# A change to a kernel

A Trainium2 kernel in Tile. Each change is traced through the code before it is run; then its result is given, and at the end why.

## The inputs

From the reference program:

~~~python
D_MODEL = 1024
BATCH = 1
SEQ = 512
DEPTH = 1
PLE_DIM = 256
RET_HEADS = 4
RET_QK_DIM = 256
RET_V_DIM = 512
RET_CHUNK = 128
MLA_HEADS = 8
MLA_NOPE_DIM = 128
MLA_ROPE_DIM = 64
MLA_QK_DIM = MLA_NOPE_DIM + MLA_ROPE_DIM
MLA_V_DIM = 128
MLA_Q_LORA = 384
MLA_KV_LORA = 256
ATTN_BLOCK = 128
D_FF = 4 * D_MODEL
ROPE_BASE = 10000.0
RMS_EPS = 1e-6
RET_QK_W = RET_HEADS * RET_QK_DIM
RET_V_W = RET_HEADS * RET_V_DIM
MLA_V_W = MLA_HEADS * MLA_V_DIM
IN_SIZES = (RET_QK_W, RET_QK_W, RET_V_W, RET_V_W, MLA_Q_LORA, MLA_KV_LORA, MLA_ROPE_DIM, D_MODEL, D_MODEL)
IN_WIDTH = sum(IN_SIZES)
kernel_name = "hybrid_retention_mla_gated_block"
_drawn_inputs = setup_inputs
def setup_inputs(seed: int = 0) -> dict:
    key = jax.random.key(seed)
    ks = jax.random.split(key, 24)
    def dense(k, shape, fan_in):
        return jax.random.normal(k, shape, jnp.float32) * (fan_in ** -0.5)
    def gain(k, n):
        return 1.0 + 0.05 * jax.random.normal(k, (DEPTH, n), jnp.float32)
    x = jax.random.normal(ks[0], (BATCH, SEQ, D_MODEL), jnp.float32)
    p = jax.random.normal(ks[1], (DEPTH, BATCH, SEQ, PLE_DIM), jnp.float32)
    offset = jax.random.randint(ks[2], (BATCH, 1), 0, 1024, dtype=jnp.int32)
    positions = offset + jnp.arange(SEQ, dtype=jnp.int32)[None, :]
    return {
        "x": x,
        "p": p,
        "positions": positions,
        "norm_mix": gain(ks[3], D_MODEL),
        "w_in": dense(ks[4], (DEPTH, D_MODEL, IN_WIDTH), D_MODEL),
        "ret_norm": gain(ks[5], RET_V_W),
        "q_lat_norm": gain(ks[6], MLA_Q_LORA),
        "kv_lat_norm": gain(ks[7], MLA_KV_LORA),
        "w_uq": dense(ks[8], (DEPTH, MLA_Q_LORA, MLA_HEADS * MLA_QK_DIM), MLA_Q_LORA),
        "w_ukv": dense(ks[9], (DEPTH, MLA_KV_LORA, MLA_HEADS * (MLA_NOPE_DIM + MLA_V_DIM)), MLA_KV_LORA),
        "q_norm": gain(ks[10], MLA_QK_DIM),
        "k_norm": gain(ks[11], MLA_QK_DIM),
        "w_br": dense(ks[12], (DEPTH, RET_V_W, D_MODEL), RET_V_W),
        "w_bm": dense(ks[13], (DEPTH, MLA_V_W, D_MODEL), MLA_V_W),
        "w_o": dense(ks[14], (DEPTH, D_MODEL, D_MODEL), D_MODEL),
        "norm_mlp": gain(ks[15], D_MODEL),
        "w_up": dense(ks[16], (DEPTH, D_MODEL, D_FF), D_MODEL),
        "w_down": dense(ks[17], (DEPTH, D_FF, D_MODEL), D_FF),
        "norm_ple": gain(ks[18], D_MODEL),
        "w_ple_gate": dense(ks[19], (DEPTH, D_MODEL, D_MODEL), D_MODEL),
        "w_ple": dense(ks[20], (DEPTH, PLE_DIM, D_MODEL), PLE_DIM),
    }
def setup_inputs(seed=0):
    import zlib
    import numpy as np
    out = dict(_drawn_inputs(seed))
    spreads = {}
    factors = {'ret_norm': 14.997,
     'q_lat_norm': 8.0,
     'kv_lat_norm': 8.0,
     'q_norm': 8.0,
     'k_norm': 8.0,
     'norm_ple': 61.116,
     'norm_mlp': 3.755}
    for name, (base, spread) in spreads.items():
        noise = np.random.default_rng([zlib.crc32(name.encode()), seed]).standard_normal(out[name].shape)
        drawn = base * np.exp(spread * noise) if base else spread * noise
        out[name] = __import__('jax').numpy.asarray(drawn.astype(out[name].dtype))
    for name, factor in factors.items():
        out[name] = (out[name] * factor).astype(out[name].dtype)
    return out
~~~

## The kernel

This version passes the check below.

~~~python
from contextlib import ExitStack
import numpy as np
import concourse.bass as bass
import concourse.tile as tile
from concourse import mybir
from concourse._compat import with_exitstack
F32 = mybir.dt.float32
F32R = mybir.dt.float32r
I32 = mybir.dt.int32
AF = mybir.ActivationFunctionType
ALU = mybir.AluOpType
AX = mybir.AxisListType
P = 128
S = 512
D = 1024
RH, RQK, RV = 4, 256, 512
MH, NOPE, ROPE, VD = 8, 128, 64, 128
QL, KVL = 384, 256
QKD = NOPE + ROPE
DFF = 4096
EPS = 1e-6
O_RQ, O_RK, O_RV, O_RG, O_CQ, O_CKV, O_KR, O_GR, O_GM = 0, 1024, 2048, 4096, 6144, 6528, 6784, 6848, 7872
G_MIX, G_RET, G_QL, G_KVL, G_QN, G_QA, G_QB, G_KN, G_KR, G_MLP, G_PLE, G_N = (
    0, 8, 24, 27, 29, 30, 31, 32, 33, 34, 42, 50)
C_ID, C_MASK, C_IND, C_INVR, C_INVM, C_SGN, C_N = 0, 128, 256, 260, 261, 262, 263
NDYN, NW, NRAW, AHEAD = 63, 3, 3, 1
def _tiles(w, rows, cols):
    m = w[rows][:, cols]
    nk = m.shape[0] // P
    return m.reshape(nk, P, m.shape[1]).transpose(1, 0, 2).reshape(P, nk * m.shape[1])
def _rng(a, n):
    return np.arange(a, a + n)
def chunk_specs():
    spec = {}
    def add(key, name, rows, cols):
        spec[key] = (len(rows) // P * len(cols), lambda w: _tiles(w[name], rows, cols))
    half = ROPE // 2
    cat = np.concatenate
    kr = cat([_rng(O_KR, half), _rng(O_KR + half, half), _rng(O_KR + half, half), _rng(O_KR, half)])
    first = cat([_rng(O_CKV, KVL), kr])
    full = _rng(0, D)
    for k in range(8):
        add(("a1", k), "w_in", _rng(k * P, P), first)
    for n in range(3):
        add(("cq", n), "w_in", full, _rng(O_CQ + n * P, P))
    for h in range(MH):
        spec["kq", h] = (2 * P + 3 * P, lambda w, h=h: cat([
            _tiles(w["w_ukv"], _rng(0, KVL), _rng(h * 256, P)), _tiles(w["w_uq"], _rng(0, QL), _rng(h * QKD, P))], axis=1))
    for p in range(4):
        add(("v", p), "w_ukv", _rng(0, KVL), cat([_rng(h * 256 + P, P) for h in (2 * p, 2 * p + 1)]))
    for gq in range(2):
        ac = cat([_rng((4 * gq + i) * QKD + NOPE, half) for i in range(4)])
        add(("qr", gq), "w_uq", _rng(0, QL), cat([ac, ac + half]))
    for n in range(8):
        add(("gr", n), "w_in", full, _rng(O_GR + n * P, P))
        for k in range(2):
            add(("gm", n, k), "w_in", _rng(k * S, S), _rng(O_GM + n * P, P))
        for key, name in (("bm", "w_bm"), ("o", "w_o"), ("pg", "w_ple_gate")):
            add((key, n), name, full, _rng(n * P, P))
    for h in range(RH):
        for key, o in (("rq", O_RQ), ("rk", O_RK)):
            for n in range(2):
                if h:
                    add((key, h, n), "w_in", full, _rng(o + h * RQK + n * P, P))
                else:
                    for k in range(2):
                        add((key, h, n, k), "w_in", _rng(k * S, S), _rng(o + h * RQK + n * P, P))
        for k in range(4):
            add(("rv", h, k), "w_in", _rng(2 * k * P, 2 * P), _rng(O_RV + h * RV, RV))
            add(("rg", h, k), "w_in", full, _rng(O_RG + h * RV + k * P, P))
            add(("br", h, k), "w_br", _rng(h * RV, RV), _rng(2 * k * P, 2 * P))
    for gg in range(2):
        for n in range(16):
            add(("up", gg, n), "w_up", full, _rng((16 * gg + n) * P, P))
        for n in range(8):
            for k in range(2):
                add(("dn", gg, n, k), "w_down", _rng((16 * gg + 8 * k) * P, D), _rng(n * P, P))
    for n in range(2):
        add(("ple", n), "w_ple", _rng(0, 256), _rng(4 * n * P, 4 * P))
    return spec
def constants():
    c = np.zeros((P, C_N), np.float32)
    c[:, C_ID:C_ID + P] = np.eye(P)
    c[:, C_MASK:C_MASK + P] = np.where(np.tril(np.ones((P, P))) > 0, 0.0, -1e30)
    for i in range(4):
        c[32 * i:32 * i + 32, C_IND + i] = 1.0
    c[:, C_INVR] = 10000.0 ** (-np.arange(128, dtype=np.float64) / 128)
    c[:, C_INVM] = np.tile(10000.0 ** (-np.arange(32, dtype=np.float64) / 32), 4)
    c[64:96, C_SGN] = -1.0
    c[96:128, C_SGN] = 1.0
    log_g = np.log1p(-np.exp2(-5.0 - np.arange(RH)))
    diff = (np.arange(640) - 128)[None, :] - np.arange(P)[:, None]
    dec = np.where(diff >= 0, np.exp(np.maximum(diff, 0)[None] * log_g[:, None, None]), 0.0) * RQK ** -0.5
    return c, dec.astype(np.float32)
@with_exitstack
def trunk_layer(ctx: ExitStack, tc: tile.TileContext, xT, pT, pos, gains, const, decay, wstream, outT):
    nc = tc.nc
    cpool = ctx.enter_context(tc.tile_pool(name="cpool", bufs=1))
    dyn = ctx.enter_context(tc.tile_pool(name="dyn", bufs=NDYN))
    wpool = ctx.enter_context(tc.tile_pool(name="wpool", bufs=NW))
    small = ctx.enter_context(tc.tile_pool(name="small", bufs=3))
    psum = ctx.enter_context(tc.tile_pool(name="psum", bufs=8, space=bass.MemoryType.PSUM))
    TT, STT, TS = nc.vector.tensor_tensor, nc.vector.scalar_tensor_tensor, nc.vector.tensor_scalar
    ACT = nc.scalar.activation
    def MM(*a, **k):
        return tc.keep_in_program_order(nc.tensor.matmul(*a, **k))
    def T(name, dtype=F32):
        return dyn.tile([P, S], dtype, tag="t", name=name)
    def B(name):
        return psum.tile([P, S], F32, tag="ps", name=name)
    def sm(name, m=4, keep=False):
        return small.tile([P, m], F32, tag=name if keep else f"s_{name}", name=name, bufs=1 if keep else 2)
    cst = cpool.tile([P, C_N], F32, tag="cst", name="cst")
    gn = cpool.tile([P, G_N], F32, tag="gn", name="gn")
    ones = cpool.tile([P, 32], F32, tag="ones", name="ones")
    maskr = cpool.tile([P, 3 * P], F32R, tag="maskr", name="maskr")
    identr = cpool.tile([P, P], F32R, tag="identr", name="identr")
    ath = cpool.tile([P, 1408], F32R, tag="ath", name="ath")
    atl = cpool.tile([P, 1408], F32R, tag="atl", name="atl")
    ident = cst[:, C_ID:C_ID + P]
    def g(col):
        return gn[:, col:col + 1]
    def at(j):
        o, n = ((640, 512), (256, 384), (1152, 256), (0, 256))[j]
        return ath[:, o:o + n], atl[:, o:o + n]
    spec = chunk_specs()
    offset, o = {}, 0
    for key, (width, _) in spec.items():
        offset[key] = o
        o += P * width
    steps, wt = [], {}
    def step(key, fn, *args):
        steps.append((key, fn, args))
    def load_chunk(key):
        width, o = spec[key][0], offset[key]
        nm = "_".join(str(x) for x in key)
        raw = wpool.tile([P, width], F32, tag="wraw", name="wr_" + nm, padded_shape=[P, 1024], bufs=NRAW)
        nc.sync.dma_start(raw, wstream[o:o + P * width].rearrange("(p c) -> p c", p=P))
        hi = wpool.tile([P, width], F32R, tag="whi", name="wh_" + nm, padded_shape=[P, 1024])
        lo = wpool.tile([P, width], F32R, tag="wlo", name="wl_" + nm, padded_shape=[P, 1024])
        ACT(hi, raw, AF.Copy)
        TT(lo, raw, hi.bitcast(F32), op=ALU.subtract)
        wt[key] = (hi, lo)
    def run_steps():
        order = list(dict.fromkeys(k for k, _, _ in steps if k is not None))
        assert set(order) == set(spec), set(order) ^ set(spec)
        rank = {k: i for i, k in enumerate(order)}
        loaded = len(wt)
        for key, fn, args in steps:
            if key is not None:
                while loaded < min(len(order), rank[key] + 1 + AHEAD):
                    load_chunk(order[loaded])
                    loaded += 1
                fn(wt[key], *args)
            else:
                fn(*args)
    def mm3(ps, stat, mov, first, last):
        (sh, sl), (mh, ml) = stat, mov
        MM(ps, sl, mh, start=first, stop=False)
        MM(ps, sh, ml, start=False, stop=False)
        MM(ps, sh, mh, start=False, stop=last)
    def cut(pair, a, n=P):
        return pair[0][:, a:a + n], pair[1][:, a:a + n]
    def split(src, name, scale=None, hi=None, lo=None):
        hi = T(name + "h", F32R) if hi is None else hi
        lo = T(name + "l", F32R) if lo is None else lo
        if scale is None:
            ACT(hi, src, AF.Copy)
            TT(lo, src, hi.bitcast(F32), op=ALU.subtract)
        else:
            ACT(hi, src, AF.Copy, scale=scale)
            STT(lo, src, scale, hi.bitcast(F32), op0=ALU.mult, op1=ALU.subtract)
        return hi, lo
    def proj(ps, acts, w, base=0, stride=P, k0=0, k1=None):
        n = len(acts)
        for k in range(k0, n if k1 is None else k1):
            mm3(ps, cut(w, base + (k - k0) * stride), acts[k], k == 0, k == n - 1)
        return ps
    def rsqrt(y, a, m):
        t = sm(f"nt{m}", m)
        TS(y.bitcast(I32), a.bitcast(I32), 1, None, op0=ALU.logical_shift_right)
        TS(y.bitcast(I32), y.bitcast(I32), -1, 0x5F3759DF, op0=ALU.mult, op1=ALU.add)
        for _ in range(3):
            TT(t, y, y, op=ALU.mult)
            STT(t, t, -0.5, a, op0=ALU.mult, op1=ALU.mult)
            STT(y, t, 1.5, y, op0=ALU.add, op1=ALU.mult)
    def stats(st, sq, rows=P, mov=None, first=True, last=True):
        mov = ones[0:rows, 0:1] if mov is None else mov
        for b in range(4):
            MM(st[:, b], sq[0:rows, b * P:b * P + P], mov, start=first and b == 0, stop=last and b == 3,
               skip_group_check=True)
    def blocks(ps, c):
        return ps[:, 0:4 * c].rearrange("p (b c) -> p b c", c=c)
    def bcast(ps, col):
        for b in range(4):
            MM(ps[:, b * P:b * P + P], col(b).to_broadcast((P, P)), ident, is_transpose=True, start=b == 0,
               stop=b == 3, skip_group_check=True)
        return ps
    V = {}
    nc.scalar.dma_start(gn, gains)
    posi = dyn.tile([P, S], I32, tag="t", name="posi")
    nc.gpsimd.dma_start(cst, const)
    nc.gpsimd.dma_start(posi, pos.partition_broadcast(P))
    xs, xg = [], []
    for k in range(8):
        t = T(f"x{k}")
        nc.sync.dma_start(t, xT[:, k])
        xs.append(t)
        if k < 3:
            load_chunk(("a1", k))
            xg.append(split(t, f"xg{k}", g(G_MIX + k)))
    nc.vector.memset(ones, 1.0)
    nc.vector.memset(ath[:, 0:P].bitcast(F32), 0.0)
    nc.vector.memset(atl[:, 0:P].bitcast(F32), 0.0)
    nc.vector.memset(maskr.bitcast(F32), 0.0)
    def first_products(w, k):
        if k == 0:
            V["pA"] = [B(f"pA{n}") for n in range(3)]
        if k >= 3:
            xg.append(split(xs[k], f"xg{k}", g(G_MIX + k)))
        for n in range(3):
            mm3(V["pA"][n], cut(w, n * P), xg[k], k == 0, k == 7)
        ACT(xs[k], xs[k], AF.Square)
        if k:
            TT(xs[0], xs[0], xs[k], op=ALU.add)
    def latent_kv():
        V["ckv"] = [split(V["pA"][n], f"ckv{n}", g(G_KVL + n)) for n in range(2)]
        sq = [T(f"sqkv{n}") for n in range(2)]
        for n in range(2):
            ACT(sq[n], V["pA"][n], AF.Square)
        sqk, kz = T("sqkr"), T("kz")
        ACT(sqk[0:ROPE], V["pA"][2][0:ROPE], AF.Square)
        ACT(kz, V["pA"][2], AF.Copy, scale=g(G_KR))
        TT(sq[0], sq[0], sq[1], op=ALU.add)
        V.update(sqkv=sq[0], sqkr=sqk, kz=kz)
    def latent_q(w, n):
        ps = proj(B(f"pcq{n}"), xg, w)
        V.setdefault("cq", []).append(split(ps, f"cq{n}", g(G_QL + n)))
        sq = T(f"sqcq{n}")
        ACT(sq, ps, AF.Square)
        if n:
            TT(V["sqcq"], V["sqcq"], sq, op=ALU.add)
        else:
            V["sqcq"] = sq
    def mean_rsqrt(name, st, n):
        a, r = sm(name + "a"), sm(name, keep=True)
        TS(a, st.rearrange("p b c -> p (b c)"), 1.0 / n, EPS, op0=ALU.mult, op1=ALU.add)
        rsqrt(r, a, 4)
        return r, a
    def x_stats():
        st = blocks(B("stx"), 1)
        stats(st, xs[0])
        V["rx"], _ = mean_rsqrt("rx", st, D)
        V["rx2"] = sm("rx2", keep=True)
        TT(V["rx2"], V["rx"], V["rx"], op=ALU.mult)
    def kv_stats():
        rx, rx2 = V["rx"], V["rx2"]
        pr = bcast(B("prx"), lambda b: rx[:, b:b + 1])
        V["rbc"] = T("rbc")
        ACT(V["rbc"], pr, AF.Copy)
        ps = B("stkv")
        st = blocks(ps, 2)
        stats(st[:, :, 0:1], V["sqkv"], last=False)
        stats(st[:, :, 1:2], V["sqkr"], ROPE, first=False)
        akv, rkv, rho = sm("akv"), sm("rkv"), sm("rho", keep=True)
        TT(akv, st[:, :, 0], rx2, op=ALU.mult)
        TS(akv, akv, 1.0 / KVL, EPS, op0=ALU.mult, op1=ALU.add)
        rsqrt(rkv, akv, 4)
        TT(rho, akv, rkv, op=ALU.mult)
        TT(rkv, rkv, rx, op=ALU.mult)
        V["f2"], V["f1"] = (sm(n, 16, keep=True).rearrange("p (b c) -> p b c", c=4) for n in ("f2", "f1"))
        V["skr"] = sm("skr", keep=True)
        for i in range(2):
            TT(V["f2"][:, :, i], rkv, rkv, op=ALU.mult)
            nc.vector.tensor_copy(V["f1"][:, :, i], rkv)
        TT(V["skr"], st[:, :, 1], rx2, op=ALU.mult)
        V["rho"] = rho
    def q_stats():
        st = blocks(B("stcq"), 1)
        stats(st, V["sqcq"])
        acq, rcq = sm("acq"), sm("rcq")
        TT(acq, st[:, :, 0], V["rx2"], op=ALU.mult)
        TS(acq, acq, 1.0 / QL, EPS, op0=ALU.mult, op1=ALU.add)
        rsqrt(rcq, acq, 4)
        TT(rcq, rcq, V["rx"], op=ALU.mult)
        for i in (2, 3):
            TT(V["f2"][:, :, i], rcq, rcq, op=ALU.mult)
            TS(V["f1"][:, :, i], rcq, QKD ** -0.5, None, op0=ALU.mult)
    def trig(name, posf, inv):
        ang, kf, c_, s_ = T(name + "a"), T(name + "k"), T(name + "c"), T(name + "s")
        TS(ang, posf, inv, None, op0=ALU.mult)
        TS(kf, ang, 1.0 / (2 * np.pi), 12582912.0, op0=ALU.mult, op1=ALU.add)
        TS(kf, kf, 12582912.0, None, op0=ALU.subtract)
        rest = 2 * np.pi
        for bits in (7, 7, 7, 0):
            e = np.floor(np.log2(rest))
            part = float(np.float32(rest))
            if bits:
                part = float(np.floor(rest / 2.0 ** (e - bits + 1)) * 2.0 ** (e - bits + 1))
            STT(ang, kf, -part, ang, op0=ALU.mult, op1=ALU.add)
            rest -= part
        TS(ang, ang, 3.1415925, -3.1415925, op0=ALU.min, op1=ALU.max)
        return ang, c_, s_
    def mask_parts():
        ACT(maskr[:, P:2 * P], cst[:, C_MASK:C_MASK + P], AF.Copy)
        ACT(identr, ident, AF.Copy)
    def sincos(ang, c_, s_):
        tc.keep_in_program_order(ACT(s_, ang, AF.Sin))
        tc.keep_in_program_order(ACT(c_, ang, AF.Sin, scale=0.5))
        ACT(c_, c_, AF.Square)
        TS(c_, c_, -2.0, 1.0, op0=ALU.mult, op1=ALU.add)
        return c_, s_
    def angles():
        posf = T("posf")
        nc.vector.tensor_copy(posf, posi)
        V["posf"] = posf
        V["am"] = trig("tm", posf, cst[:, C_INVM:C_INVM + 1])
    def tables():
        V["cm"], V["sn"] = sincos(*V["am"])
    def ret_angles():
        V["ar"] = trig("tr", V["posf"], cst[:, C_INVR:C_INVR + 1])
    def ret_sincos():
        V["cr"], V["sr"] = sincos(*V["ar"])
    def ret_tables():
        for key in ("cr", "sr"):
            TT(V[key], V[key], V["rbc"], op=ALU.mult)
    def rotary_key():
        prh = bcast(B("prho"), lambda b: V["rho"][:, b:b + 1])
        t1, t2, kr, kz = T("t1"), T("t2"), T("krot"), V["kz"]
        TT(t1[0:64], kz[0:64], V["cm"][0:64], op=ALU.mult)
        STT(t2[0:64], kz[64:128], cst[64:128, C_SGN:C_SGN + 1], V["sn"][64:128], op0=ALU.mult, op1=ALU.mult)
        TT(t1[0:64], t1[0:64], t2[0:64], op=ALU.add)
        TT(kr[0:64], t1[0:64], prh[0:64], op=ALU.mult)
        TT(kr[64:128], t1[0:64], prh[0:64], op=ALU.mult)
        V["kp"] = split(kr, "kp")
    H = [dict() for _ in range(MH)]
    zm, mo = [None] * 8, [None] * MH
    def kq_head(w, h):
        for key, acts, base, gain in (("k", V["ckv"], 0, G_KN), ("q", V["cq"], 2 * P, G_QN)):
            ps = proj(B(f"p{key}{h}"), acts, w, base)
            H[h][key] = split(ps, f"{key}{h}", g(gain))
            H[h]["sq" + key] = T(f"sq{key}{h}")
            ACT(H[h]["sq" + key], ps, AF.Square)
    def value_pair(w, p):
        v = []
        for bb in range(2):
            ps = B(f"pv{p}{bb}")
            hi, lo = T(f"v{p}{bb}h", F32R), T(f"v{p}{bb}l", F32R)
            for i in range(2):
                b = 2 * bb + i
                for k in range(2):
                    c = slice(i * 256, i * 256 + 256)
                    mm3(ps[:, c], cut(V["ckv"][k], b * P), cut(w, k * 256, 256), k == 0, k == 1)
            for i in range(2):
                b = 2 * bb + i
                c = slice(i * 256, i * 256 + 256)
                v.append(split(ps[:, c], None, V["f1"][:, b, 0:1], hi=hi[:, c], lo=lo[:, c]))
        H[2 * p]["v"] = [cut(x, 0) for x in v]
        H[2 * p + 1]["v"] = [cut(x, P) for x in v]
    def query_rotary(w, gq):
        cm, sn = V["cm"], V["sn"]
        pa = proj(B(f"pqa{gq}"), V["cq"], w, 0, 2 * P)
        pb = proj(B(f"pqb{gq}"), V["cq"], w, P, 2 * P)
        sa, sb = T(f"sa{gq}"), T(f"sb{gq}")
        ACT(sa, pa, AF.Square)
        ACT(sb, pb, AF.Square)
        o1, o2, t1, t2 = T(f"o1{gq}"), T(f"o2{gq}"), T(f"qt1{gq}"), T(f"qt2{gq}")
        STT(o1, pa, g(G_QA), cm, op0=ALU.mult, op1=ALU.mult)
        STT(t2, pa, g(G_QA), sn, op0=ALU.mult, op1=ALU.mult)
        STT(t1, pb, g(G_QB), sn, op0=ALU.mult, op1=ALU.mult)
        STT(o2, pb, g(G_QB), cm, op0=ALU.mult, op1=ALU.mult)
        TT(o1, o1, t1, op=ALU.subtract)
        TT(o2, o2, t2, op=ALU.add)
        TT(sa, sa, sb, op=ALU.add)
        h1, l1 = split(o1, f"qr1{gq}")
        h2, l2 = split(o2, f"qr2{gq}")
        for i in range(4):
            t = dyn.tile([P, S], F32R, tag="qp", name=f"qp{gq}{i}", bufs=6)
            for j, srct in enumerate((h1, h2, l1, l2)):
                nc.sync.dma_start(t[32 * j:32 * j + 32].bitcast(F32), srct[32 * i:32 * i + 32].bitcast(F32))
            H[4 * gq + i]["qp"] = t
        V["sa"] = sa
    def rotary_stats(gq):
        st = blocks(B(f"sqr{gq}"), 4)
        stats(st, V["sa"], mov=cst[:, C_IND:C_IND + 4])
        for i in range(2):
            ad = sm(f"ad{i}", 16).rearrange("p (b c) -> p b c", c=4)
            for c in range(2):
                nc.vector.tensor_copy(ad[:, :, c], V["skr"])
            TT(ad[:, :, 2:4], st[:, :, 2 * i:2 * i + 2], V["f2"][:, :, 2:4], op=ALU.mult)
            V["ad", 2 * gq + i] = ad
    def pair_sums(p):
        ps = B(f"sums{p}")
        for i, (h, key) in enumerate(((2 * p, "sqk"), (2 * p + 1, "sqk"), (2 * p, "sqq"), (2 * p + 1, "sqq"))):
            MM(ps[32 * i:32 * i + 32], ones, H[h][key], start=True, stop=True, tile_position=(0, 32 * i),
               skip_group_check=True)
        V["sums", p] = T(f"sums{p}")
        ACT(V["sums", p], ps, AF.Copy)
    def pair_stats(p):
        sums, ps = V["sums", p], B(f"st{p}")
        for b in range(4):
            MM(ps[:, b * P:b * P + P], sums[:, b * P:b * P + P], ident, is_transpose=True, start=b == 0, stop=b == 3,
               skip_group_check=True)
        st = ps.rearrange("p (b c r) -> p b c r", b=4, r=32)[:, :, :, 0]
        a, r, nsc = sm("ha", 16), sm("hr", 16), sm("nsc", 8)
        ab, rb = (t.rearrange("p (b c) -> p b c", c=4) for t in (a, r))
        nb = nsc.rearrange("p (b c) -> p b c", c=2)
        TT(ab, st, V["f2"], op=ALU.mult)
        TT(ab, ab, V["ad", p], op=ALU.add)
        TS(a, a, 1.0 / QKD, EPS, op0=ALU.mult, op1=ALU.add)
        rsqrt(r, a, 16)
        TT(rb, rb, V["f1"], op=ALU.mult)
        TS(nb, rb[:, :, 2:4], -1.0, None, op0=ALU.mult)
        for i in range(2):
            H[2 * p + i].update(rk=rb[:, :, i:i + 1], rq=rb[:, :, 2 + i:3 + i], nsc=nb[:, :, i])
    def head_factor(h):
        d = H[h]
        pb = bcast(B(f"pbk{h}"), lambda b: d["rk"][:, b])
        d["kf"] = T(f"kf{h}")
        ACT(d["kf"], pb, AF.Copy)
    def scores(h):
        d = H[h]
        (qh, ql), (kh, kl), (kph, kpl), qp = d["q"], d["k"], V["kp"], d["qp"]
        pr = wpool.tile([P, 1280], F32, tag="prob", name=f"p{h}", bufs=2)
        mx, ng, sums, rs = sm("mx"), sm("ng"), sm("sums"), sm("rs")
        cols = []
        for b in range(4):
            N, used = max(256, (b + 1) * P), (b + 1) * P
            bs = slice(b * P, b * P + P)
            ps = B(f"sc{h}{b}")
            MM(ps[:, 0:N], ql[:, bs], kh[:, 0:N], start=True, stop=False)
            MM(ps[:, 0:N], qh[:, bs], kl[:, 0:N], start=False, stop=False)
            MM(ps[:, 0:N], qp[:, bs], kpl[:, 0:N], start=False, stop=False)
            MM(ps[:, 0:N], qp[:, bs], kph[:, 0:N], start=False, stop=False)
            MM(ps[:, 0:N], qh[:, bs], kh[:, 0:N], start=False, stop=False)
            if b:
                MM(ps[:, N - 256:N], identr, maskr[:, 0:256], start=False, stop=True)
            else:
                MM(ps[:, 0:256], identr, maskr[:, P:P + 256], start=False, stop=True)
            o = b * (b + 1) // 2 * P
            p = pr[:, o:o + used]
            nc.vector.tensor_tensor_reduce(out=p, in0=ps[:, 0:used], in1=d["kf"][:, 0:used], scale=1.0, scalar=-3e38,
                                           op0=ALU.mult, op1=ALU.max, accum_out=mx[:, b:b + 1])
            cols.append(p)
        for b0, b1 in ((0, 2), (2, 4)):
            TT(ng[:, b0:b1], mx[:, b0:b1], d["nsc"][:, b0:b1], op=ALU.mult)
            for b in range(b0, b1):
                ACT(cols[b], cols[b], AF.Exp, bias=ng[:, b:b + 1], scale=d["rq"][:, b], accum_out=sums[:, b:b + 1])
            nc.vector.reciprocal(rs[:, b0:b1], sums[:, b0:b1])
            for b in range(b0, b1):
                TS(cols[b], cols[b], rs[:, b:b + 1], None, op0=ALU.mult)
        d["p"] = cols
    def transposes(h):
        pr = H[h]["p"]
        for nm, js, dst in (("a", (3, 1), 128), ("b", (0,), 640), ("c", (2,), 1152)):
            ps = B(f"pt{h}{nm}")
            o = 0
            for j in js:
                for b in range(j, 4):
                    MM(ps[:, o:o + P], pr[b][:, j * P:j * P + P], ident, is_transpose=True, start=o == 0,
                       stop=j == js[-1] and b == 3, skip_group_check=True)
                    o += P
            split(ps[:, 0:o], None, hi=ath[:, dst:dst + o], lo=atl[:, dst:dst + o])
    def attend(h):
        ps = B(f"mo{h}")
        for j in range(4):
            N = max(256, (4 - j) * P)
            mm3(ps[:, S - N:S], H[h]["v"][j], at(j), j == 0, j == 3)
        mo[h] = T(f"mo{h}")
        ACT(mo[h], ps, AF.Copy)
    gate_ps = {}
    def gate_m(w, n, half):
        if half == 0:
            gate_ps[n] = B(f"gm{n}")
        proj(gate_ps[n], xg, w, k0=4 * half, k1=4 * half + 4)
        if half == 1:
            zm[n] = T(f"zm{n}")
            TT(zm[n], gate_ps[n], V["rbc"], op=ALU.mult)
    def mo_split(h):
        mo[h] = split(mo[h], f"mos{h}")
    def branch_m(w, n):
        ps = proj(B(f"bm{n}"), mo, w)
        tc.keep_in_program_order(ACT(zm[n], zm[n], AF.Sigmoid))
        TT(zm[n], zm[n], ps, op=ALU.mult)
    ret, sgr, mixed = [None] * 8, [None] * 8, [None] * 8
    R = [dict(rog=[None] * 4, og=[]) for _ in range(RH)]
    def ret_qk(w, h, key, n, half=None):
        d = R[h]
        if half is None:
            ps = proj(B(f"{key}{h}{n}"), xg, w)
        else:
            if half == 0:
                d["half"] = B(f"{key}{h}{n}")
            ps = proj(d["half"], xg, w, k0=4 * half, k1=4 * half + 4)
            if half == 0:
                return
        a, b = T(f"{key}a{h}{n}"), T(f"{key}b{h}{n}")
        TT(a, ps, V["cr"] if n == 0 else V["sr"], op=ALU.mult)
        TT(b, ps, V["sr"] if n == 0 else V["cr"], op=ALU.mult)
        if n == 0:
            d[key] = (a, b)
        else:
            a0, b0 = d[key]
            TT(a0, a0, a, op=ALU.subtract)
            TT(b0, b0, b, op=ALU.add)
            d[key] = (split(a0, f"{key}x{h}"), split(b0, f"{key}y{h}"))
    def ret_v(w, h, kk):
        d = R[h]
        if kk == 0:
            d["pv"] = [B(f"rv{h}{b}") for b in range(4)]
        for k in range(2):
            for b in range(4):
                mm3(d["pv"][b], cut(xg[2 * kk + k], b * P), cut(w, k * 512, 512), kk + k == 0, kk == 3 and k == 1)
        if kk == 3:
            d["v"] = [split(d["pv"][b], f"rv{h}{b}", V["rx"][:, b:b + 1]) for b in range(4)]
    def ret_scores(h):
        d = R[h]
        dec = cpool.tile([P, 640], F32, tag="dec", name=f"dec{h}")
        tc.keep_in_program_order(nc.sync.dma_start(dec, decay[h]))
        for j in range(4):
            N = max(256, (4 - j) * P)
            ps = B(f"rs{h}{j}")
            for c in range(2):
                mm3(ps[:, 0:N], cut(d["rk"][c], j * P), cut(d["rq"][c], S - N, N), c == 0, c == 1)
            s32 = T(f"s{h}{j}")
            d0 = P + S - N - j * P
            TT(s32[:, 0:N], ps[:, 0:N], dec[:, d0:d0 + N], op=ALU.mult)
            split(s32[:, 0:N], None, hi=at(j)[0], lo=at(j)[1])
    def ret_attend(h):
        d = R[h]
        for m in range(4):
            ps = B(f"ro{h}{m}")
            for j in range(4):
                N = max(256, (4 - j) * P)
                mm3(ps[:, S - N:S], cut(d["v"][j], m * P), at(j), j == 0, j == 3)
            t, sq = T(f"og{h}{m}"), T(f"sqo{h}{m}")
            ACT(t, ps, AF.Copy, scale=g(G_RET + 4 * h + m))
            d["og"].append(t)
            ACT(sq, ps, AF.Square)
            if m:
                TT(d["sq"], d["sq"], sq, op=ALU.add)
            else:
                d["sq"] = sq
    def ret_stats(h):
        st = blocks(B(f"so{h}"), 1)
        stats(st, R[h]["sq"])
        R[h]["r"], _ = mean_rsqrt(f"ro{h}", st, RV)
    def ret_factor(h):
        r = R[h]["r"]
        R[h]["bc"] = bcast(B(f"pbo{h}"), lambda b: r[:, b:b + 1])
        for m in range(4):
            TT(R[h]["og"][m], R[h]["og"][m], R[h]["bc"], op=ALU.mult)
    def ret_gate(w, h, m):
        ps = proj(B(f"rg{h}{m}"), xg, w)
        z, sg = T(f"z{h}{m}"), T(f"sg{h}{m}")
        TT(z, ps, V["rbc"], op=ALU.mult)
        tc.keep_in_program_order(ACT(sg, z, AF.Sigmoid))
        TT(z, z, sg, op=ALU.mult)
        R[h]["rog"][m] = z
    def ret_gated(h):
        d = R[h]
        for m in range(4):
            TT(d["og"][m], d["og"][m], d["rog"][m], op=ALU.mult)
            d["rog"][m] = split(d["og"][m], f"rog{h}{m}")
    def branch_r(w, h, half):
        for i in range(2):
            n = 2 * half + i
            ps = proj(B(f"br{h}{n}"), R[h]["rog"], w, i * P, 2 * P)
            if h == 0:
                ret[n] = T(f"ret{n}")
                ACT(ret[n], ps, AF.Copy)
            else:
                TT(ret[n], ret[n], ps, op=ALU.add)
    def gate_r(w, n):
        ps = proj(B(f"gr{n}"), xg, w)
        sgr[n] = T(f"gr{n}")
        TT(sgr[n], ps, V["rbc"], op=ALU.mult)
        ACT(sgr[n], sgr[n], AF.Sigmoid)
    def mix(n):
        TT(ret[n], ret[n], sgr[n], op=ALU.mult)
        TT(ret[n], ret[n], zm[n], op=ALU.add)
        mixed[n] = split(ret[n], f"mix{n}")
    x2, x2g, x3g, pw = [], [], [], []
    f = [[], []]
    def square_sum(key, t, name):
        sq = T(name)
        ACT(sq, t, AF.Square)
        if key in V:
            TT(V[key], V[key], sq, op=ALU.add)
        else:
            V[key] = sq
    def out_proj(w, n):
        t = T(f"xr{n}")
        nc.sync.dma_start(t, xT[:, n])
        ps = proj(B(f"wo{n}"), mixed, w)
        TT(t, t, ps, op=ALU.add)
        x2.append(t)
        x2g.append(split(t, f"x2g{n}", g(G_MLP + n)))
        square_sum("sq2", t, f"sq2{n}")
    def token_stats(name, key):
        st = blocks(B("st" + name), 1)
        stats(st, V[key])
        V["r" + name], _ = mean_rsqrt("r" + name, st, D)
    def token_factor(name):
        pb = bcast(B("pb" + name), lambda b: V["r" + name][:, b:b + 1])
        V["bc" + name] = T("bc" + name)
        ACT(V["bc" + name], pb, AF.Copy)
    up_ps = {}
    def up(w, gg, n):
        up_ps[gg, n] = proj(B(f"up{gg}{n}"), x2g, w)
    def up_out(gg, n):
        u = T(f"u{gg}{n}")
        STT(u, up_ps[gg, n], 0.0, V["bcx2"], op0=ALU.max, op1=ALU.mult)
        ACT(u, u, AF.Square)
        f[gg].append(split(u, f"f{gg}{n}"))
    def down(w, gg, n, k2):
        if k2 == 0:
            V["dn"] = B(f"dn{gg}{n}")
        ps = V["dn"]
        for k in range(8):
            mm3(ps, cut(w, k * P), f[gg][8 * k2 + k], k2 + k == 0, k2 == 1 and k == 7)
        if k2 == 1:
            TT(x2[n], x2[n], ps, op=ALU.add)
            if gg == 1:
                x3g.append(split(x2[n], f"x3g{n}", g(G_PLE + n)))
                square_sum("sq3", x2[n], f"sq3{n}")
    def ple_in():
        V["pp"] = []
        for k in range(2):
            t = T(f"p{k}")
            nc.sync.dma_start(t, pT[:, k])
            V["pp"].append(split(t, f"pp{k}"))
    def ple(w, half):
        for i in range(4):
            ps = proj(B(f"pw{half}{i}"), V["pp"], w, i * P, 4 * P)
            t = T(f"pw{half}{i}")
            ACT(t, ps, AF.Copy)
            pw.append(t)
    pg_ps = {}
    def ple_gate(w, n, cuts=1):
        N = S // cuts
        pg_ps[n] = []
        for c in range(cuts):
            ps = B(f"pg{n}{c}")
            for k in range(8):
                mm3(ps[:, 0:N], cut(w, k * P), cut(x3g[k], c * N, N), k == 0, k == 7)
            pg_ps[n].append(ps[:, 0:N])
    def ple_out(n):
        N = S // len(pg_ps[n])
        z = T(f"zg{n}")
        for c, ps in enumerate(pg_ps[n]):
            cs = slice(c * N, c * N + N)
            TT(z[:, cs], ps, V["bcx3"][:, cs], op=ALU.mult)
            ACT(z[:, cs], z[:, cs], AF.Sigmoid)
            TT(z[:, cs], z[:, cs], pw[n][:, cs], op=ALU.mult)
            TT(z[:, cs], z[:, cs], x2[n][:, cs], op=ALU.add)
            nc.sync.dma_start(outT[n * P:n * P + P, cs], z[:, cs])
    fillers = [(("gm", n, half), gate_m, n, half) for n in range(8) for half in range(2)]
    fillers.append((None, ret_tables))
    fillers += [((key, 0, n, half), ret_qk, 0, key, n, half) for key in ("rq", "rk") for n in range(2) for half in range(2)]
    def fill(n=1):
        for _ in range(n):
            if fillers and fillers[0][0] is None:
                step(*fillers.pop(0))
            if fillers:
                step(*fillers.pop(0))
    for k in range(8):
        step(("a1", k), first_products, k)
    step(None, latent_kv)
    step(("cq", 0), latent_q, 0)
    step(None, x_stats)
    step(None, angles)
    step(("cq", 1), latent_q, 1)
    step(None, kv_stats)
    step(None, tables)
    step(("cq", 2), latent_q, 2)
    fill(2)
    step(None, rotary_key)
    step(None, q_stats)
    step(("v", 0), value_pair, 0)
    step(("qr", 0), query_rotary, 0)
    step(("kq", 0), kq_head, 0)
    step(None, mask_parts)
    step(("kq", 1), kq_head, 1)
    step(None, rotary_stats, 0)
    fill(1)
    step(None, pair_sums, 0)
    step(None, ret_angles)
    fill(1)
    step(None, pair_stats, 0)
    step(None, ret_sincos)
    fill(2)
    step(None, head_factor, 0)
    step(None, head_factor, 1)
    for h in range(MH):
        p, more = h // 2, h + 2 < MH
        step(None, scores, h)
        if h % 2 == 0:
            if more:
                step(("kq", h + 2), kq_head, h + 2)
            else:
                fill(2)
            if h:
                step(None, attend, h - 1)
            if more:
                step(("kq", h + 3), kq_head, h + 3)
            else:
                fill(1)
            if h == 2:
                step(("qr", 1), query_rotary, 1)
            step(None, transposes, h)
            if h == 2:
                step(None, rotary_stats, 1)
            fill(1)
        else:
            if more:
                step(None, pair_sums, p + 1)
                step(("v", p + 1), value_pair, p + 1)
                step(None, pair_stats, p + 1)
            else:
                fill(1)
            step(None, attend, h - 1)
            fill(1)
            step(None, transposes, h)
            if more:
                step(None, head_factor, h + 1)
                step(None, head_factor, h + 2)
            fill(1)
        for i in range(3 if h >= 6 else 0):
            step(None, mo_split, 3 * (h - 6) + i)
    fill(1)
    step(None, attend, MH - 1)
    step(None, mo_split, MH - 2)
    fill(len(fillers))
    step(None, mo_split, MH - 1)
    for n in range(8):
        step(("bm", n), branch_m, n)
    for h in range(RH):
        for key in ("rq", "rk"):
            for n in range(2 if h else 0):
                step((key, h, n), ret_qk, h, key, n)
        for k in range(4):
            step(("rv", h, k), ret_v, h, k)
        step(None, ret_scores, h)
        gates = [(("rg", h, m), ret_gate, h, m) for m in range(4)]
        if h == 0:
            for _ in range(2):
                step(*gates.pop(0))
        else:
            for k in range(4):
                step(("br", h - 1, k), branch_r, h - 1, k)
        step(None, ret_attend, h)
        step(*gates.pop(0))
        step(None, ret_stats, h)
        step(*gates.pop(0))
        step(None, ret_factor, h)
        for gt in gates:
            step(*gt)
        step(None, ret_gated, h)
    for n in range(3):
        step(("gr", n), gate_r, n)
    for k in range(4):
        step(("br", RH - 1, k), branch_r, RH - 1, k)
        step(None, mix, 2 * k)
        for n in (2 * k + 3, 2 * k + 4):
            if n < 8:
                step(("gr", n), gate_r, n)
        step(None, mix, 2 * k + 1)
    for n in range(8):
        step(("o", n), out_proj, n)
    for gg in range(2):
        for n in range(16):
            step(("up", gg, n), up, gg, n)
            if (gg, n) == (0, 0):
                step(None, token_stats, "x2", "sq2")
            elif (gg, n) == (0, 1):
                step(None, token_factor, "x2")
                step(None, up_out, 0, 0)
                step(None, up_out, 0, 1)
            else:
                step(None, up_out, gg, n)
        if gg == 1:
            step(None, ple_in)
        for n in range(8):
            for k in range(2):
                step(("dn", gg, n, k), down, gg, n, k)
    step(("ple", 0), ple, 0)
    step(("pg", 0), ple_gate, 0)
    step(None, token_stats, "x3", "sq3")
    step(("ple", 1), ple, 1)
    step(None, token_factor, "x3")
    step(None, ple_out, 0)
    for n in range(1, 8):
        step(("pg", n), ple_gate, n, 2 if n == 7 else 1)
        step(None, ple_out, n)
    run_steps()
def _host(inputs):
    x = np.asarray(inputs["x"])[0]
    w = {k: np.asarray(inputs[k])[0] for k in ("w_in", "w_uq", "w_ukv", "w_br", "w_bm", "w_o", "w_up", "w_down", "w_ple_gate", "w_ple")}
    v = {k: np.asarray(inputs[k])[0] for k in ("norm_mix", "ret_norm", "q_lat_norm", "kv_lat_norm", "q_norm", "k_norm", "norm_mlp", "norm_ple")}
    def cols(a):
        return np.ascontiguousarray(a.reshape(-1, P).T)
    qa, qb = v["q_norm"][128:160], v["q_norm"][160:192]
    ka, kb = v["k_norm"][128:160], v["k_norm"][160:192]
    gains = np.concatenate([
        cols(v["norm_mix"]), cols(v["ret_norm"]), cols(v["q_lat_norm"]), cols(v["kv_lat_norm"]),
        v["q_norm"][:128, None], np.tile(qa, 4)[:, None], np.tile(qb, 4)[:, None],
        v["k_norm"][:128, None], np.concatenate([ka, kb, kb, ka])[:, None],
        cols(v["norm_mlp"]), cols(v["norm_ple"])], axis=1)
    const, dec = constants()
    stream = np.concatenate([fn(w).reshape(-1) for _, fn in chunk_specs().values()])
    return {
        "xT": np.ascontiguousarray(x.T.reshape(8, P, S).transpose(1, 0, 2)),
        "pT": np.ascontiguousarray(np.asarray(inputs["p"])[0, 0].T.reshape(2, P, S).transpose(1, 0, 2)),
        "pos": np.ascontiguousarray(np.asarray(inputs["positions"])[0]),
        "gains": np.ascontiguousarray(gains),
        "const": const,
        "decay": dec,
        "wstream": stream,
    }
def kernel(**inputs):
    import concourse.bacc as _bacc
    from concourse.bass_utils import run_bass_kernel_spmd as _run
    arrays = _host(inputs)
    nc = _bacc.Bacc("TRN2", target_bir_lowering=False, num_devices=1)
    args = [nc.dram_tensor(n, a.shape, mybir.dt.from_np(a.dtype), kind="ExternalInput").ap() for n, a in arrays.items()]
    args.append(nc.dram_tensor("outT", (D, S), F32, kind="ExternalOutput").ap())
    with tile.TileContext(nc) as tc:
        trunk_layer(tc, *args)
    r = _run(nc, [arrays], core_ids=[0])
    return np.ascontiguousarray(r.results[0]["outT"].T)[None]
~~~

## The check

Each version is built for the chip and then run in the instruction-level simulator with its race detector on. The run must end, and the outputs must be finite and agree with the reference within bounds. A version can fail by a data race, a semaphore race, a deadlock, NaN or inf, wrong values, a read of memory that it has not written, or a refusal by the build. The simulator fills memory that was never written with NaN and refuses most reads of bytes that still belong to an earlier tile. Tile gives a tile its slot at its first write; tiles of one tag take their slots in the order in which the code first writes them, while other ready work may be reordered; a deadlock over slots is found when the kernel is built.

## Change 1, to the kernel above

~~~diff
--- before.py
+++ after.py
@@ -23,7 +23,7 @@
 G_MIX, G_RET, G_QL, G_KVL, G_QN, G_QA, G_QB, G_KN, G_KR, G_MLP, G_PLE, G_N = (
     0, 8, 24, 27, 29, 30, 31, 32, 33, 34, 42, 50)
 C_ID, C_MASK, C_IND, C_INVR, C_INVM, C_SGN, C_N = 0, 128, 256, 260, 261, 262, 263
-NDYN, NW, NRAW, AHEAD = 63, 3, 3, 1
+NDYN, NW, NRAW, AHEAD, EARLY = 61, 3, 3, 1, 1
 def _tiles(w, rows, cols):
     m = w[rows][:, cols]
     nk = m.shape[0] // P
@@ -52,9 +52,12 @@
         ac = cat([_rng((4 * gq + i) * QKD + NOPE, half) for i in range(4)])
         add(("qr", gq), "w_uq", _rng(0, QL), cat([ac, ac + half]))
     for n in range(8):
-        add(("gr", n), "w_in", full, _rng(O_GR + n * P, P))
         for k in range(2):
             add(("gm", n, k), "w_in", _rng(k * S, S), _rng(O_GM + n * P, P))
+            if n < EARLY:
+                add(("gr", n, k), "w_in", _rng(k * S, S), _rng(O_GR + n * P, P))
+        if n >= EARLY:
+            add(("gr", n), "w_in", full, _rng(O_GR + n * P, P))
         for key, name in (("bm", "w_bm"), ("o", "w_o"), ("pg", "w_ple_gate")):
             add((key, n), name, full, _rng(n * P, P))
     for h in range(RH):
@@ -571,12 +574,22 @@
                 ACT(ret[n], ps, AF.Copy)
             else:
                 TT(ret[n], ret[n], ps, op=ALU.add)
-    def gate_r(w, n):
-        ps = proj(B(f"gr{n}"), xg, w)
+    def gate_r(w, n, half=None):
+        if half is None:
+            ps = proj(B(f"gr{n}"), xg, w)
+        else:
+            if half == 0:
+                gate_ps["r", n] = B(f"gr{n}")
+            ps = proj(gate_ps["r", n], xg, w, k0=4 * half, k1=4 * half + 4)
+            if half == 0:
+                return
         sgr[n] = T(f"gr{n}")
         TT(sgr[n], ps, V["rbc"], op=ALU.mult)
-        ACT(sgr[n], sgr[n], AF.Sigmoid)
+        if half is None:
+            ACT(sgr[n], sgr[n], AF.Sigmoid)
     def mix(n):
+        if n < EARLY:
+            ACT(sgr[n], sgr[n], AF.Sigmoid)
         TT(ret[n], ret[n], sgr[n], op=ALU.mult)
         TT(ret[n], ret[n], zm[n], op=ALU.add)
         mixed[n] = split(ret[n], f"mix{n}")
@@ -658,6 +671,7 @@
     fillers = [(("gm", n, half), gate_m, n, half) for n in range(8) for half in range(2)]
     fillers.append((None, ret_tables))
     fillers += [((key, 0, n, half), ret_qk, 0, key, n, half) for key in ("rq", "rk") for n in range(2) for half in range(2)]
+    fillers += [(("gr", n, half), gate_r, n, half) for n in range(EARLY) for half in range(2)]
     def fill(n=1):
         for _ in range(n):
             if fillers and fillers[0][0] is None:
@@ -683,13 +697,13 @@
     step(None, mask_parts)
     step(("kq", 1), kq_head, 1)
     step(None, rotary_stats, 0)
-    fill(1)
+    fill(2)
     step(None, pair_sums, 0)
     step(None, ret_angles)
     fill(1)
     step(None, pair_stats, 0)
     step(None, ret_sincos)
-    fill(2)
+    fill(3)
     step(None, head_factor, 0)
     step(None, head_factor, 1)
     for h in range(MH):
@@ -709,9 +723,9 @@
             if h == 2:
                 step(("qr", 1), query_rotary, 1)
             step(None, transposes, h)
+            fill(1)
             if h == 2:
                 step(None, rotary_stats, 1)
-            fill(1)
         else:
             if more:
                 step(None, pair_sums, p + 1)
@@ -757,12 +771,12 @@
         for gt in gates:
             step(*gt)
         step(None, ret_gated, h)
-    for n in range(3):
+    for n in range(EARLY, EARLY + 2):
         step(("gr", n), gate_r, n)
     for k in range(4):
         step(("br", RH - 1, k), branch_r, RH - 1, k)
         step(None, mix, 2 * k)
-        for n in (2 * k + 3, 2 * k + 4):
+        for n in (EARLY + 2 * k + 2, EARLY + 2 * k + 3):
             if n < 8:
                 step(("gr", n), gate_r, n)
         step(None, mix, 2 * k + 1)
~~~

### Trace

1. The diff, hunk by hunk.
 - `NDYN` goes from 63 to 61, so tag `t` of pool `dyn` loses two [128,512] slots; `EARLY = 1` is new.
 - `chunk_specs`: ("gr",0) becomes ("gr",0,0) and ("gr",0,1), each 512 columns wide.
 - `gate_r` gains `half`, a bank in `gate_ps["r", n]`, and a deferred Sigmoid; `mix` runs that Sigmoid for n < 1.
 - `fillers` gains two entries.
 - Two fills before the head loop grow, 1 to 2 and 2 to 3.
 - In even heads `fill(1)` moves ahead of `rotary_stats(1)`.
 - The late `gr` steps now start at EARLY.

2. Do the chunk keys still match `assert set(order) == set(spec)`? The spec has gr (0,0), (0,1) and 1..7. The steps have (0,0), (0,1) from `fillers`, then 1, 2, then 3,4 / 5,6 / 7. They are equal. A half chunk is 4*128 = 512 wide, and `cut(w, (k-k0)*128)` ends at 512 for k-k0 = 3. `start` is true only at k=0 and `stop` only at k=7, with the same bank in both halves.

3. Is each `sgr` written before `mix`? mix(0) uses sgr[0] from the filler, mix(1) and mix(2) use n=1,2 from before the loop, mix(3), mix(4) use 3,4, mix(5), mix(6) use 5,6, and mix(7) uses 7. sgr[0] gets its Sigmoid exactly once, in `mix`. It is an SBUF tile, legal for ScalarE in place. The keys `("r", 0)` and `0` in `gate_ps` do not clash. This closes.

4. Is `V["rbc"]` or `V["cr"]` read too early? The first filler follows `kv_stats`, which writes rbc. Keyed fillers taken before the heads number 2+2+1+3 = 8, all gm. `ret_tables` comes after the 16th, reached in h=5, well after `ret_sincos`. This closes.

5. Slots of tag `t`: more zm tiles are live earlier, and there are two fewer slots. The keyed filler count is 8 before h=0, 9 after h=0, and 11 after h=1 (two fills). Second halves are numbers 2, 4, 6, 8, 10, so zm[0..4], five tiles, are live when h=2 begins. The old counts were 6, 7, 9, giving four.

6. Live `t` tiles at h=2, after `kq_head(5)` and before `query_rotary(1)`:
 - xg: 8 pairs, 16 (read by later gates).
 - rbc 1, cr and sr 2, kp 2: 21.
 - ckv 4, cq 6: 31 (`kq_head(6)`, `kq_head(7)` still read them).
 - cm, sn 2: 33 (`query_rotary(1)` reads them).
 - head 3: q 2, k 2, kf 1: 38 (until `scores(3)`).
 - heads 4, 5: q, k 8 and squares 4: 50 (the squares until `pair_sums(2)` in h=3).
 - v of pair 1: 4: 54 (until attend(2), attend(3)).
 - zm: 5: 59.
 - mo[0], mo[1]: 2: 61.
 Head 2's tiles and pair 0's v are already excluded as released by `scores(2)` and `attend(1)`. All 61 slots are full.

7. This must be reconciled with the passing code. There the same point holds 60 of 63. `ACT(sa, pa, AF.Square)` takes the 61st and sb the 62nd; `TT(sa, sa, sb)` depends only on those two and frees sb. o1 and t2 then reach 63, and t1 would want a 64th. Does that contradict the pass? No: with sa complete, the matmuls of `rotary_stats(1)` can run, then the PE goes on to `scores(3)`, which needs no new `t` tile, and releases five slots (q3, k3, kf3). `pair_sums(2)` matmuls release four more. VectorE work that is ready may be taken out of code order, so the passing code lives by this route. A plain program-order peak above the slot count is therefore not by itself a deadlock.

8. Does the same route exist in the changed code? The next tile in the tag's write order is sa{1}, and it needs a 62nd slot out of 61. What could free one without sa?
 - `rotary_stats(1)` does `stats(st, V["sa"], mov=...)`, matmuls that read sa.
 - `MM` wraps every matmul in `tc.keep_in_program_order`, so no later matmul passes those.
 - `scores(3)`, which frees q3, k3 and kf3, is after them. `pair_sums(2)`, which frees the squares, is after them, as are `attend(2)`, `kq_head(6)` and all later xg uses.
 - Before them stand only the projections of `query_rotary(1)` (cq stays needed), `transposes(2)` (reads prob, writes ath/atl), and gm(5,1), the moved fill. gm(5,1) frees none of these slots; its zm[5] is itself a later `t` tile.
 - cm and sn are released only after o1, t2, t1, o2 are written, and those tiles queue behind sa and sb.
 - mo[0] is released by `mo_split`, which writes new `t` tiles later in the code. zm is released only by mixing.

9. Could an item in step 6 be dead or not yet written? cr and sr are first written by `ret_sincos`, before the heads; `ret_tables` and `ret_qk` use them later. kf3 is written by `head_factor(3)` in h=1. mo[1] is written by `attend(1)`, before `kq_head(5)`. zm[4] is written by filler 10 in h=1. The `qp` tiles use another tag, and `ad`, `f1`, `f2` are in `small`. The total stays 61, so the wait for a slot closes a cycle: sa waits for `scores(3)` or something later, which waits in matmul order for `rotary_stats(1)`, which waits for sa.

10. Remaining places. SBUF shrinks by 4096 bytes per partition, so space is no issue. The open gate bank is one more tile among eight and has its own bank, so its first-matmul flag clears no other group's bits; the Trainium skill's PSUM page scopes that clearing to the bank and quadrants written. The deferred Sigmoid reads only sgr[0].

11. Weighing: indices, keys, flags and values are sound. The slot cycle at `query_rotary(1)` does not depend on timing, as both the tag's write order and matmul order are fixed. The forecast is that the build finds a deadlock over the slots of tag `t`.

Verdict before the run: it deadlocks (chance of passing: 7 in 100).

### Result

The version deadlocked.

~~~text
DeadlockException: Deadlock detected!
Tile sa1_1478 (needed by I-1480, InstActivation from kernel.py::368) is waiting for a slot of tag 't' of pool 'dyn' (bufs=61); all of that tag's slots are held by ckv0h_277, ckv0l_278, ckv1h_281, ckv1l_282, cq0h_325, cq0l_326, cq1h_398, cq1l_399, cq2h_483, cq2l_484, k3h_1046, k3l_1047, k4h_1380, k4l_1381, k5h_1430, k5l_1431, kf3_1297, kph_542, kpl_543, mo0_1244, mo1_1415, q3h_1062, q3l_1063, q4h_1396, q4l_1397, q5h_1446, q5l_1447, rbc_410, sqk4_1384, sqk5_1434, sqq4_1400, sqq5_1450, tmc_357, tms_358, trc_818, trs_819, v10h_1169, v10l_1170, v11h_1188, v11l_1189, xg0h_89, xg0l_90, xg1h_101, xg1l [cut]
Tile wh_kq_6_1767 (needed by I-1769, InstActivation from kernel.py::144) is waiting for a slot of tag 'whi' of pool 'wpool' (bufs=3); all of that tag's slots are held by wh_gm_6_0_1631, wh_gm_6_1_1715, wh_v_2_1542.
Tile wr_v_3_1938 (needed by I-1939, InstDMACopy from kernel.py::141) is waiting for a slot of tag 'wraw' of pool 'wpool' (bufs=3); all of that tag's slots are held by wr_gm_7_0_1884, wr_kq_6_1765, wr_kq_7_1834.
If the tiles on a line above must be live at the same time, raise bufs= for their tag or give some of them another tag.
  line 842, in kernel: with tile.TileContext(nc) as tc:
~~~

## Trying a fix

Steps 6, 8 and 9 found it: `sa1_1478` waits, `bufs=61`. The printed holders match; the list is cut. With five zm, `sa` and `sb` need slots 62 and 63 before either can help release one. The fault is `NDYN` at 61; restoring 63 keeps every early gate.

~~~diff
--- before.py
+++ after.py
@@ -24,5 +24,5 @@
     0, 8, 24, 27, 29, 30, 31, 32, 33, 34, 42, 50)
 C_ID, C_MASK, C_IND, C_INVR, C_INVM, C_SGN, C_N = 0, 128, 256, 260, 261, 262, 263
-NDYN, NW, NRAW, AHEAD, EARLY = 61, 3, 3, 1, 1
+NDYN, NW, NRAW, AHEAD, EARLY = 63, 3, 3, 1, 1
 def _tiles(w, rows, cols):
     m = w[rows][:, cols]
~~~

With 61 held, `sa` and `sb` fill 63; `TT(sa, sa, sb)` frees `sb` for `o1`. `rotary_stats(1)` then frees `sa` for `t2`, and `scores(3)` releases five more. Later counts stay lower: about 60 plus a short-lived `s32` in retention. Pool `dyn` returns to its passing size. The risk is the exact fit at `query_rotary(1)`, where `gm(5,1)` also keeps a PSUM bank until `zm[5]`; five banks remain beside `pqa`, `pqb` and it, so passing is likely. Chance of passing: 88 in 100.

The patched version passed the check.

The run confirms that 63 slots end the deadlock with every early gate kept; the patched version was not run on a chip. The patch cures the fault and adds no order. It gives up the cut of two slots, the only line of the change undone. The pass does not show the order taken at `query_rotary(1)`, nor the forecast's count for retention. The code shows no other place to mend.

## Why change 1 failed

The deciding rule is that a tile waits for ever when every release of its tag depends on the tile itself: here on a matmul that reads it, or on the first write of a later tile of the tag, as for `cm` and `sn`. It comes from `MM`, which keeps matmuls in program order, and from the fixed order of first writes within tag `t`. Before the change 60 holders left three of 63 slots: enough for `sa` and `sb`, whose sum `rotary_stats(1)` reads.

On a chip. The build stops while the instructions are being ordered, so no program exists and nothing reaches a chip.

The trace in hindsight. The forecast was right. Steps 8 and 9 decided it, on the count of step 6, and they hold. The `zm` tiles rest on the filler count. Step 7's route through the 63-slot kernel rests on ready VectorE work being reordered. The same route, with 61 holders and 63 slots, fits the pass of the patched version, which supports it but does not show the order taken.

To carry over. When slots are cut and work that leaves long-lived tiles is moved earlier, count the live tiles of the tag at each later first write. Then check whether every release depends on the waiting tile, be it through a matmul kept in program order or through a later first write of the same tag.
